# A change to a kernel

A Trainium2 kernel in raw Bass. Each change is traced through the code before it is run; then its result is given, and at the end why.

## The inputs

From the reference program:

~~~python
D_MODEL = 1024
BATCH = 1
SEQ = 256
DEPTH = 2
HEAD_DIM = 64
ROPE_THETA = 10000.0
EPS = 1e-6
Q_BLOCK = 128
A_HEADS = 4
MOBA_BLOCK = 256
MOBA_TOPK = 3
B_HEADS = 8
B_KV_HEADS = 2
WINDOW = 128
C_HEADS = 4
C_HALF = HEAD_DIM // 2
N_BRANCH = 3
D_FF = 2816
CONV_W = 3
A_W = A_HEADS * HEAD_DIM
B_QW = B_HEADS * HEAD_DIM
B_KVW = B_KV_HEADS * HEAD_DIM
C_W = C_HEADS * HEAD_DIM
IN_SIZES = (A_W, A_W, A_W, B_QW, B_KVW, B_KVW, C_W, C_W, C_W, N_BRANCH * D_MODEL)
IN_COLS = sum(IN_SIZES)
SPLIT_POINTS = tuple(np.cumsum(IN_SIZES)[:-1].tolist())
RWKV_HEADS = 8
RWKV_HEAD_DIM = 64
RWKV_WIDTH = RWKV_HEADS * RWKV_HEAD_DIM
DECAY_LORA = 64
AAA_LORA = 64
GATE_LORA = 128
RWKV_GN_EPS = 64e-5
RWKV_COLS = 3 * RWKV_WIDTH + DECAY_LORA + AAA_LORA + GATE_LORA
CONF_WIDTH = 256
CONF_CONV_WIDTH = 31
CONF_COLS = 2 * CONF_WIDTH
SHORT_WIDTH = 256
SHORT_CONV_WIDTH = 3
SHORT_COLS = 3 * SHORT_WIDTH
N_BRANCHES = 3
GATE_COLS = N_BRANCHES * D_MODEL
N_EXPERTS = 8
TOP_K = 2
def setup_inputs(seed=0):
    out = dict(first_inputs(seed))
    for name, value in second_inputs(seed + 1).items():
        if name != "x":
            out[name + "_2"] = value
    return out
def setup_inputs(seed=0):
    import zlib
    import numpy as np
    out = dict(_drawn_inputs(seed))
    spreads = {}
    factors = {'qn_a': 7.883,
     'kn_a': 8.0,
     'qn_b': 8.0,
     'kn_b': 8.0,
     'sinks': 7.046,
     'qn_c': 3.396,
     'kn_c': 3.256,
     'subln': 3.274,
     'conv_b': 4.725,
     'rwkv_w2_2': 8.0,
     'rwkv_a0_2': 5.546,
     'rwkv_k_k_2': 43.535,
     'rwkv_k_a_2': 7.489,
     'rwkv_ln_g_2': 30.483,
     'rwkv_ln_b_2': 29.517,
     'conf_dw_b_2': 5.206,
     'conf_ln_g_2': 21.696,
     'conf_ln_b_2': 23.408}
    for name, (base, spread) in spreads.items():
        noise = np.random.default_rng([zlib.crc32(name.encode()), seed]).standard_normal(out[name].shape)
        drawn = base * np.exp(spread * noise) if base else spread * noise
        out[name] = __import__('jax').numpy.asarray(drawn.astype(out[name].dtype))
    for name, factor in factors.items():
        out[name] = (out[name] * factor).astype(out[name].dtype)
    return out
~~~

## The kernel

This version passes the check below. Parts that the changes do not touch are left out, as marked.

~~~python
from contextlib import ExitStack
import numpy as np
import concourse.bass as bass
from concourse import mybir
F32 = mybir.dt.float32
F32R = mybir.dt.float32r
ALU = mybir.AluOpType
ACT = mybir.ActivationFunctionType
AX = mybir.AxisListType
P = 128
SEQ = 256
TB = SEQ // P
D = 1024
KT = D // P
DEPTH = 2
# ... lines 16 to 19 left out
UNIT = 2048
# ... lines 21 to 36 left out
FFN = 3 * FJ
MIX2_0 = DEPTH * LAYER1
FFN_0 = MIX2_0 + MIX2
# ... lines 40 to 42 left out
RING = 4
# ... lines 44 to 46 left out
SPLIT = 3
# ... lines 48 to 54 left out
BRANCHES = {"b1": [(c, b) for c in range(4) for b in (0, 1, 2)],
            "b2": [(0, 1), (0, 2), (1, 1), (1, 2), (0, 0), (1, 0)] + [(c, b) for c in (2, 3) for b in (1, 2, 0)]}
# ... lines 57 to 87 left out
    def done(self, *key):
        self.now += 1
        self.steps[key] = (self.kind, self.now - self.start)
        return self.sem, 1
# ... lines 92 to 98 left out
    def of(self, *key):
        return self.sem, self._value(*(self.steps.get(key) or self.known.get(key, ("once", 1))))
# ... lines 101 to 115 left out
def emit(nc, known, stream, par_d, cst_d, rows_d, x_d, out_d, n_stages):
    ctx = ExitStack()
    with ctx:
# ... lines 119 to 123 left out
        ring = sb("ring", RING * UNIT)
        ring_at = nc.sbuf_base - 4 * RING * UNIT
        par = sb("par", PAR.size)
        cst = sb("cst", CST.size)
        norm_rows = sb("norm_rows", 2 * D)
        group_rows = sb("group_rows", 2 * 512)
        xres = sb("xres", TB * D)
        xT = sb("xT", KT * SEQ)
        xT_at = nc.sbuf_base - 4 * KT * SEQ
        gates = sb("gates", 24 * SEQ)
        yT = sb("yT", KT * SEQ)
        small = sb("small", 512)
        mh = sb("minus_half", 1)
        Z = sb("Z", 21504)
        z_at = nc.sbuf_base - 4 * 21504
        def rounded(name, at, width, base=None):
            return nc.alloc_sbuf_tensor_at(name, [P, width], F32R, offset=(z_at if base is None else base) + 4 * at)[:, :]
        w_hi, w_lo = rounded("w_hi", 0, SPLIT * UNIT), rounded("w_lo", SPLIT * UNIT, SPLIT * UNIT)
        x_hi, x_lo = (rounded(n, a, KT * SEQ).rearrange("p (k n) -> p k n", k=KT)
                      for n, a in (("x_hi", 13440), ("x_lo", 15488)))
        h_hi, h_lo = (rounded(n, a, 1024).rearrange("p (b c n) -> p b c n", b=2, c=2)
                      for n, a in (("h_hi", 17536), ("h_lo", 18560)))
        in_hi = rounded("in_hi", 17408, 2 * UNIT)
# ... lines 147 to 152 stand in the diff
            return w[:, (n % SPLIT) * UNIT:(n % SPLIT + 1) * UNIT]
        banks = [ctx.enter_context(nc.psum_tensor(f"bank{i}", [P, 512], F32))[:, :] for i in range(8)]
        def pr(name, i=0, n=1):
            a, _ = PAR.at[name]
            return par[:, a + i:a + i + n]
        def ct(name, i=0, n=None):
            a, w = CST.at[name]
            return cst[:, a + i:a + (w if n is None else i + n)]
        small_at = {}
        def sm(name, width):
            if name not in small_at:
                used = sum(w for _, w in small_at.values())
                assert used + width <= 512
                small_at[name] = (used, width)
            a, w = small_at[name]
            return small[:, a:a + w]
        T = steps("matmul_done")
        A = steps("scalar_done")
        V = steps("vector_done")
        G = steps("pool_done")
        s_head = ctx.enter_context(nc.semaphore("head_loaded"))
        s_const = ctx.enter_context(nc.semaphore("const_loaded"))
        s_par = ctx.enter_context(nc.semaphore("par_loaded"))
# ... lines 176 to 179 left out
        s_slot = [ctx.enter_context(nc.semaphore(f"slot{i}_loaded")) for i in range(RING)]
        s_moe_slot = [ctx.enter_context(nc.semaphore(f"moe_slot{i}_loaded")) for i in range(MOE_RING)]
        block = ctx.enter_context(nc.Block())
        def slot(u):
            return ring[:, (u % RING) * UNIT:(u % RING + 1) * UNIT]
        def slot_lo(u):
            return ring_lo[:, (u % RING) * UNIT:(u % RING + 1) * UNIT]
        def loaded(u):
            return s_slot[u % RING], 16 * (u // RING + 1)
        def moe_slot(i):
            return slot(i % MOE_RING)
# ... lines 191 to 207 left out
        def attention_schedule():
            out, gate = [], 0
            for t in range(len(JOBS) + 3):
# ... lines 211 to 221 left out
                elif gate and t % 2 == 0 and 9 + 5 + gate - 1 + 2 < N_IN1:
                    out.append(("split", 9 + 5 + gate - 1 + 2))
# ... lines 224 to 226 left out
        class Filler:
            def __init__(self, half, whole):
                self.half, self.whole, self.pos = half, whole, 0
            def __call__(self, halves):
                for _ in range(halves):
                    n = 7 + self.pos // 2
                    if n < N_IN2:
                        self.half(n, self.pos % 2)
# ... lines 235 to 253 left out
        xk = xT.rearrange("p (k n) -> p k n", k=KT)
# ... lines 255 to 266 left out
        xe_hi, xe_lo = (rounded(n, a, KT * P).rearrange("p (k n) -> p k n", k=KT)
                        for n, a in (("xe_hi", 13440), ("xe_lo", 14464)))
        hT_hi, hT_lo = (rounded(n, a, 512).rearrange("p (b n) -> p b n", b=2) for n, a in (("hT_hi", 15488), ("hT_lo", 16000)))
# ... lines 270 to 307 left out
        def _(sp):
# ... lines 309 to 314 left out
            for u in range(n_main):
                if u >= RING:
                    split = any(f <= u - RING < f + FFN for f in ffn_starts)
                    sp.wait_ge(*(V.of("lo", u - RING) if split else T.of("unit", u - RING)))
                sp.dma_start(slot(u), stream[u]).then_inc(s_slot[u % RING], 16)
# ... lines 320 to 322 left out
            if n_stages == 4:
# ... lines 324 to 327 left out
                def turn(n, peeled, expert, next_expert):
                    where["turn"] = n
                    for i in range(2, FFN + 2):
                        if i < FFN:
                            if i - MOE_RING >= 2:
                                sp.wait_ge(*V.of("moe_lo", i - MOE_RING))
                            elif i == 2:
                                sp.wait_ge(*(T.of("unit", last_unit(2)) if peeled else V.before("moe_lo", FFN - 1)))
# ... lines 336 to 343 left out
                for i in range(2):
                    sp.wait_ge(*T.of("unit", last_unit(i)))
# ... lines 346 to 360 left out
        def _(pe):
# ... lines 362 to 377 left out
            def rows(src, w, first, last):
                wv = w.rearrange("p (c n) -> p c n", c=2)
                for c in range(2):
                    for tb in range(TB):
                        for half in range(2):
                            r = mm(banks[2 * tb + half], src(c)[:, tb * P:(tb + 1) * P],
                                   wv[:, c, half * 512:(half + 1) * 512], start=(first and c == 0),
                                   stop=(last and c == 1))
                return r
            def features_split(bank, w, x):
                for c in range(2):
                    for k in range(KT):
                        at = slice(k * 256 + c * P, k * 256 + (c + 1) * P)
                        for a, b in ((0, 0), (0, 1), (1, 0)):
                            r = mm(bank[:, c * SEQ:(c + 1) * SEQ], w[a][:, at], x[b][:, k, :],
                                   start=(k == 0 and a == b), stop=(k == KT - 1 and a == 1))
                return r
# ... lines 395 to 401 left out
            def ffn_parts(n):
                return (part(w_hi, n), part(w_lo, n)), (x_hi, x_lo)
            def rows_split(j, n):
                for c in range(2):
                    for tb in range(TB):
                        for half in range(2):
                            for a, b in ((h_hi, w_hi), (h_lo, w_hi), (h_hi, w_lo)):
                                r = mm(banks[2 * tb + half], a[:, j % 2, c, tb * P:(tb + 1) * P],
                                       part(b, n)[:, c * D + half * 512:c * D + (half + 1) * 512],
# ... lines 411 to 413 left out
            def project(l, blk, splits, u0, last_ready):
                for n in range(N_PROJ):
                    pe.wait_ge(*loaded(u0 + n))
                k_at = [0, splits[0], splits[0] + splits[1]]
                late = BRANCHES[blk][-1][1]
                for n, (c, b) in enumerate(BRANCHES[blk]):
# ... lines 420 to 424 left out
                    for half in range(2):
                        for k in range(k_at[b], k_at[b] + splits[b]):
                            wv = slot(u0 + k // 2).rearrange("p (c n) -> p c n", c=2)
                            col = (2 * c + half) * P
                            r = mm(bank[:, half * SEQ:(half + 1) * SEQ], wv[:, k % 2, col:col + P], yk[:, k, :],
                                   start=(k == k_at[b]), stop=(k == k_at[b] + splits[b] - 1))
                    r.then_inc(*T.done("branch", blk, l, n))
                for n in range(N_PROJ):
                    T.steps[("unit", u0 + n)] = T.steps[("branch", blk, l, 11)]
            def project_out(l, blk, u0):
                for n in range(N_OUT):
                    u = u0 + n
                    pe.wait_ge(*loaded(u))
                    pe.wait_ge(*V.of("merged", blk, l, 11))
                    at = 8 * BRANCHES[blk][0][1] + 2 * n
                    rows(lambda c: gk[:, at + c, :], slot(u), n == 0, n == N_OUT - 1).then_inc(*T.done("unit", u))
            def block1(l):
                u0 = l * LAYER1
# ... lines 443 to 445 left out
                def unit(n):
                    u = u0 + n
                    pe.wait_ge(*(G if n >= POOL_SPLIT else V).of("lo", u))
                    if n == 0:
                        pe.wait_ge(*V.of("x_lo", "b1", l))
                    if n >= 4:
                        pe.wait_ge(*A.of("in1", l, n - 4))
                    product = tokens_split if n in (2, 8) else features_split
                    product(banks[4 + n % 4], (in_half(n), slot_lo(u)), (x1_hi, x1_lo)).then_inc(*T.done("unit", u))
                for n in range(9):
                    unit(n)
# ... lines 457 to 463 left out
                for i, (c, m) in enumerate(QK_PAIRS):
                    w = m * SEQ
                    ones = "ones64" if c < 9 else "ones32"
                    if i < 5:
                        unit(9 + i)
# ... lines 469 to 476 left out
                for kind, n in SCHED:
                    if kind == "gate":
                        unit(9 + n)
# ... lines 480 to 519 left out
                project(l, "b1", (2, 4, 2), u0 + N_IN1, lambda: pe.wait_ge(*V.of("cnormed", l)))
                project_out(l, "b1", u0 + N_IN1 + N_PROJ)
                turn_wide(wide, "f1", l, [V.of("normed", "f1", l, tb) for tb in range(TB)])
                f0 = u0 + N_IN1 + N_PROJ + N_OUT
                for (kind, j), n in FFN_UNIT.items():
                    u = f0 + n
                    pe.wait_ge(*V.of("lo", u))
                    if n == 0:
                        pe.wait_ge(*V.of("x_lo", "f1", l))
# ... lines 529 to 531 left out
                    else:
                        if j >= 2:
                            pe.wait_ge(*V.of("conv", kind, l, j - 2))
                        r = features_split(banks[4 + 2 * (j % 2) + (kind == "up")], *ffn_parts(n))
                    r.then_inc(*T.done("unit", u))
                    T.same((kind, l, j), ("unit", u))
# ... lines 538 to 544 left out
            def swiglu():
                for (kind, j), n in FFN_UNIT.items():
                    u = FFN_0 + n
                    pe.wait_ge(*V.of("lo", u))
                    if n == 0:
                        pe.wait_ge(*V.of("x_lo", "f2", 0))
# ... lines 551 to 553 left out
                    else:
                        if j >= 2:
                            pe.wait_ge(*V.of("dense_hidden", j - 2))
                        r = features_split(banks[4 + 2 * (j % 2) + (kind == "up")], *ffn_parts(n))
                    r.then_inc(*T.done("unit", u))
                    T.same(("dense_" + kind, j), ("unit", u))
            def rwkv(l, fill, conformer):
# ... lines 561 to 576 left out
                for x, src, ready in ((2, v_, V.of("shift", l, 5)), (0, b_, V.of("bn", l)), (1, k_, V.of("kt", l))):
# ... lines 578 to 671 left out
                        pe.wait_ge(*V.of("us", l, c))
                        for t in range(4):
                            dst, two = banks[3][:, t * P:(t + 1) * P], slice(t * P, (t + 1) * P)
                            mm(dst, tm[ch, 0, p, two], us[ch, two], start=True, stop=False)
                            r = mm(dst, tm[ch, 1, p, two], tm[ch, 2, p, two], start=False, stop=True)
                        r.then_inc(*T.done("s", l, c))
                        for t in range(4):
                            dst = banks[2][ch, t * P:(t + 1) * P]
                            if c:
                                mm(dst, r_[:, t, tc_], state[:, t, :], start=True, stop=False)
                            for x in range(2):
                                d, hv = dst[:, x * HD:(x + 1) * HD], slice(t * P + x * HD, t * P + (x + 1) * HD)
                                mm(d, gram[:, 4 * x + t, 128 + 64 * cc:192 + 64 * cc], us[:, hv], start=(c == 0), stop=False)
                                r = mm(d, gram[:, 4 * x + t, 384 + 64 * cc:448 + 64 * cc], tm[:, 2, p, hv],
                                       start=False, stop=(c == 0 or x == 1))
                        r.then_inc(*T.done("o", l, c))
                for tb in range(TB):
                    r = mm(banks[tb], pg[:, tb * P:(tb + 1) * P], pr(f"g2{l}", 0, 512), start=True, stop=True)
                r.then_inc(*T.done("outgate", l))
            def mixer(l, u0):
                ready = [V.of("final_x", DEPTH - 1) if l == 0 else V.of("x2", 0, tb) for tb in range(TB)]
                turn_wide(xr, "b2", l, ready)
                def half(n, c):
# ... lines 695 to 711 stand in the diff
                    if step == 0:
                        pe.wait_ge(*V.of("confconv", l))
                        pe.wait_ge(*A.of("in2", l, fill.next_unit() - 4))
                    else:
                        pe.wait_ge(*A.of("confsq", l))
                    src = (ctmp, conf)[step]
                    for i in range(2):
                        r = mm(bank[:, step * SEQ:(step + 1) * SEQ], ct("mean256"), src[:, i, :], start=(i == 0),
                               stop=(i == 1))
                    r.then_inc(*T.done(("confmean", "confvar")[step], l))
                    if step:
                        pe.wait_ge(*A.of("confrms", l))
                rwkv(l, fill, conformer)
                fill(99)
                pe.wait_ge(*A.of("confy", l))
                pe.wait_ge(*V.of("shorty", l))
                for n in range(N_IN2 - 4, N_IN2):
                    pe.wait_ge(*A.of("in2", l, n))
                def turn_rwkv():
                    pe.wait_ge(*V.of("gated", l))
                    for t in range(4):
                        for tb in range(TB):
                            r = nc.tensor.transpose(banks[t // 2][:, (t % 2) * SEQ + tb * P:(t % 2) * SEQ + (tb + 1) * P],
# ... lines 735 to 737 left out
                project(l, "b2", (4, 2, 2), u0 + N_IN2, turn_rwkv)
                project_out(l, "b2", u0 + N_IN2 + N_PROJ)
# ... lines 740 to 742 left out
            if n_stages >= 3:
                mixer(0, MIX2_0)
                swiglu()
            if n_stages == 4:
                mixer(1, MIX2_1)
                pe.wait_ge(*A.of("xT", "f2", 1))
                pe.wait_ge(*V.of("xT", "f2", 1))
# ... lines 750 to 769 left out
                def scatter(tb, out):
                    for half in range(2):
                        r = mm(out[half], pickT[:, tb * P:(tb + 1) * P], y_m[:, half * 512:(half + 1) * 512],
                               start=True, stop=True)
                    return r
                def turn(n, peeled):
                    where["turn"] = n
                    def up(kind, j):
# ... lines 778 to 782 left out
                        for k in range(KT):
                            for a, b in ((xe_hi, w_hi), (xe_lo, w_hi), (xe_hi, w_lo)):
                                r = mm(banks[4 + (kind == "up")][:, 0:256], a[:, k, :], part(b, i)[:, k * 256:(k + 1) * 256],
# ... lines 786 to 798 left out
                    def down(j):
# ... lines 800 to 805 left out
                        for c in range(2):
                            for half in range(2):
                                for a, b in ((hT_hi, w_hi), (hT_lo, w_hi), (hT_hi, w_lo)):
                                    r = mm(banks[half], a[:, j % 2, c * P:(c + 1) * P],
                                           part(b, i)[:, c * D + half * 512:c * D + (half + 1) * 512],
# ... lines 811 to 852 left out
        def _(sc):
            act_ = nc.scalar.activation
            def xT_out(tag, l, gain):
                for k in (0, 1, 4, 5):
                    sc.wait_ge(*T.of("turned", tag, l, k | 1))
                    src = banks[k // 2][:, (k % 2) * SEQ:(k % 2 + 1) * SEQ]
                    act_(xk[:, k, :], src, ACT.Copy, scale=pr(gain, k) if gain else 1.0)\
                        .then_inc(*A.done("xT", tag, l))
            def x_hi_out(tag, l, gain, dst=x_hi):
                for k in range(KT):
                    sc.wait_ge(*T.of("turned", tag, l, k | 1))
                    act_(dst[:, k, :], banks[k // 2][:, (k % 2) * SEQ:(k % 2 + 1) * SEQ], ACT.Copy,
                         scale=pr(gain, k) if gain else 1.0).then_inc(*A.done("x_hi", tag, l, k))
            def ffn_split(f0, n):
                sc.wait_ge(*loaded(f0 + n))
                if n >= SPLIT:
                    sc.wait_ge(*T.of("unit", f0 + n - SPLIT))
                act_(part(w_hi, n), slot(f0 + n), ACT.Copy).then_inc(*A.done("hi", f0 + n))
# ... lines 871 to 882 left out
            def block1(l):
                u0 = l * LAYER1
# ... lines 885 to 887 left out
                def split(n):
                    if n < N_IN1:
                        sc.wait_ge(*loaded(u0 + n))
                        if n >= 2:
                            sc.wait_ge(*T.of("unit", u0 + n - 2))
                        act_(in_half(n), slot(u0 + n), ACT.Copy).then_inc(*A.done("hi", u0 + n))
                split(0)
                if l == 0:
                    sc.wait_ge(s_head, 32)
                x_hi_out("b1", l, f"attn_norm{l}", x1_hi)
                split(1)
                sc.wait_ge(*V.of("lamsum", l))
                act_(sm("lamexp", 2), sm("lamsum", 2), ACT.Exp).then_inc(*A.done("lamexp", l))
                def unit(n):
                    u = u0 + n
                    bank = banks[4 + n % 4]
                    sc.wait_ge(*T.of("unit", u))
                    if n == 0 and l:
                        sc.wait_ge(*V.of("merged", "b1", l - 1, 11))
                    if n in (2, 8):
                        c = 0 if n == 2 else 384
                        act_(vtm[:, :, c:c + 256], bank.rearrange("p (b n) -> p b n", b=TB), ACT.Copy)\
                            .then_inc(*A.done("in1", l, n))
                    elif n == 5:
                        act_(qk[:, 8 * SEQ:9 * SEQ], bank[:, 0:SEQ], ACT.Copy).then_inc(*A.done("q8", l))
                        act_(squares[:, 8 * SEQ:9 * SEQ], bank[:, 0:SEQ], ACT.Square).then_inc(*A.done("square", l, 8))
                        act_(msk[:, 0, 0:SEQ], bank[:, SEQ:2 * SEQ], ACT.Copy).then_inc(*A.done("in1", l, n))
                    elif n < 9:
                        c = QK_TILES[2 * n]
                        act_(squares[:, c * SEQ:(c + 2) * SEQ], bank, ACT.Square).then_inc(*A.done("square", l, c + 1))
                        act_(qk[:, c * SEQ:(c + 2) * SEQ], bank, ACT.Copy).then_inc(*A.done("in1", l, n))
                    else:
                        func, scale = (ACT.Copy, 1.0) if n < 14 else (ACT.Exp, -1.0)
                        act_(gk[:, 2 * (n - 9):2 * (n - 9) + 2, :], bank.rearrange("p (b n) -> p b n", b=2), func,
                             scale=scale).then_inc(*A.done("in1", l, n))
                for n in range(9):
                    split(n + 2)
                    unit(n)
                    if n == 7:
                        sc.wait_ge(*T.of("vb", l))
                        act_(vtm[:, :, 256:384], banks[3][:, 0:SEQ].rearrange("p (b n) -> p b n", b=TB), ACT.Copy)\
                            .then_inc(*A.done("vb", l))
                for i, (c, m) in enumerate(QK_PAIRS):
                    if i < 5:
                        split(11 + i)
                        unit(9 + i)
# ... lines 934 to 942 left out
                for kind, n in SCHED:
                    if kind == "gate":
                        unit(9 + n)
                    if kind == "split":
                        split(n)
                    if kind in ("gate", "split"):
# ... lines 949 to 965 left out
                    elif kind == "turn" and br != "c0":
# ... lines 967 to 970 left out
                        act_(probT[:, n % 2, :], banks[2][:, 0:384], ACT.Copy).then_inc(*A.done("probT", l, n))
                    elif kind == "value" and br != "c0" and JOBS[n][3] == 64:
# ... lines 973 to 977 left out
                        act_(yk[:, ot, :], banks[3][:, 0:SEQ], ACT.Copy).then_inc(*A.done("y", l, ot))
# ... lines 979 to 983 left out
                for n in range(2):
                    ffn_split(u0 + N_IN1 + N_PROJ + N_OUT, n)
                rms_sums("f1", l, [V.of("x_out", "b1", l)])
                x_hi_out("f1", l, f"mlp_norm{l}")
                def evacuate(kind, j):
# ... lines 989 to 995 left out
                    if j == 0:
                        sc.wait_ge(*T.of("unit", u0 + N_IN1 + N_PROJ + N_OUT - 1))
# ... lines 998 to 1000 left out
                             ACT.Identity, scale=pr(f"conv_w{l}", 2 * 44 + ch), bias=pr(f"conv_b{l}", ch))\
                            .then_inc(*A.done("tap2", kind, l, j))
                    if kind == "up":
                        sc.wait_ge(*V.of("conv", "gate", l, j))
                        act_(act[:, j % 2, :], flat(cg[:, j % 2, :, :]), ACT.Silu).then_inc(*A.done("silu1", l, j))
                with_splits(u0 + N_IN1 + N_PROJ + N_OUT, evacuate)
            def swiglu():
                def evacuate(kind, j):
                    if kind == "gate":
                        sc.wait_ge(*T.of("dense_gate", j))
                        if j >= 2:
                            sc.wait_ge(*V.of("dense_hidden", j - 2))
                        act_(act[:, j % 2, :], banks[4 + 2 * (j % 2)], ACT.Silu).then_inc(*A.done("dense_silu", j))
                with_splits(FFN_0, evacuate)
            def layer_norm_sums(tag, l, ready):
                for tb in range(TB):
                    sc.wait_ge(*ready[tb])
                    if tb:
                        sc.wait_ge(*A.last())
                    act_(lnjunk, xr[:, tb, :], ACT.Copy, accum_out=sm("lnsum", 2)[:, tb:tb + 1])\
                        .then_inc(*A.done("lnsum", tag, l, tb))
                for tb in range(TB):
                    sc.wait_ge(*V.of("negmean", tag, l))
                    sc.wait_ge(*A.last())
# ... lines 1025 to 1030 stand in the diff
                    bank = banks[4 + n % 4]
                    bv = bank.rearrange("p (b n) -> p b n", b=2)
                    sc.wait_ge(*T.of("unit", u))
                    if n == 0 and l:
                        sc.wait_ge(*T.of("unit", FFN_0 + FFN - 1))
                    if n == 0 and l == 0:
                        sc.wait_ge(*V.of("conv", "up", DEPTH - 1, FJ - 1))
                    if n < 7:
                        for c in range(2):
                            act_(rkv[:, 2 * n + c, :], bank[:, c * SEQ:(c + 1) * SEQ], ACT.Identity,
                                 scale=sm(f"omu{l}", 14)[:, 2 * n + c:2 * n + c + 1]).then_inc(*A.done("unshift", l, n))
                    elif n == 8:
                        act_(conf[:, 2:4, :], bv, ACT.Sigmoid).then_inc(*A.done("in2", l, n))
                    elif n < 12:
                        dst = conf[:, 0:2, :] if n == 7 else short[:, 2 * (n - 9):2 * (n - 9) + 2, :]
                        act_(dst, bv, ACT.Copy).then_inc(*A.done("in2", l, n))
                    else:
# ... lines 1048 to 1053 stand in the diff
                act_(pg, pg, ACT.Sigmoid).then_inc(*A.done("pg", l))
                act_(wa[0:64, :], wa[0:64, :], ACT.Tanh).then_inc(*A.done("tanh", l))
                for x, dst, bias in ((0, t0, f"w0{l}"), (1, aa, f"a0{l}")):
                    sc.wait_ge(*T.of("lora", l, x))
                    for t in range(4):
                        act_(dst[:, t, :], banks[2 * x + t // 2][:, (t % 2) * SEQ:(t % 2 + 1) * SEQ], ACT.Sigmoid,
                             bias=pr(bias, t)).then_inc(*A.done("sig" if x == 0 else "aa", l))
                for t in range(4):
                    act_(t3[:, t, :], k_[:, t, :], ACT.Square, scale=pr(f"k_k{l}", t)).then_inc(*A.done("kksq", l))
                fill(START_FILL[0])
                sc.wait_ge(*V.of("kkms", l))
                act_(flat(t3), flat(t3), ACT.Sqrt).then_inc(*A.done("kknorm", l))
                sc.wait_ge(*V.of("cum", l))
                act_(flat(ep), flat(t1), ACT.Exp, scale=-KAPPA).then_inc(*A.done("ep", l))
                sc.wait_ge(*G.of("cumex", l))
                act_(flat(t2), flat(t2), ACT.Exp, scale=-KAPPA).then_inc(*A.done("ex", l))
                sc.wait_ge(*A.of("ep", l))
                act_(flat(t1), flat(t1), ACT.Exp, scale=KAPPA).then_inc(*A.done("en", l))
                fill(START_FILL[1])
                for n, x in enumerate((2, 2, 0, 0, 1, 1)):
                    sc.wait_ge(*T.of("tm", l, n))
                    act_(tm[:, x, n % 2, :], banks[2 + n % 2], ACT.Copy).then_inc(*A.done("tm", l, n))
                fill(START_FILL[2])
                for p in range(TB):
                    fill(GRAM_FILL)
                    for lv in range(5):
                        for g in range(2):
                            sc.wait_ge(*T.of("lev", l, p, lv, g))
                            act_(flat(lev[:, 4 * g:4 * g + 4, :]), banks[2 * g], ACT.Copy)\
# ... lines 1083 to 1092 left out
                    for cc in range(2):
# ... lines 1094 to 1096 left out
                        act_(xs[ch, :], banks[0][ch, :], ACT.Copy).then_inc(*A.done("xs", l, c))
                        fill(CHUNK_FILL)
                        sc.wait_ge(*T.of("o", l, c))
                        act_(rwo[ch, p, :], banks[2][ch, :], ACT.Copy).then_inc(*A.done("o", l, c))
# ... lines 1101 to 1106 left out
                for t in range(2):
                    act_(yk[:, 2 * t:2 * t + 2, :], banks[t].rearrange("p (b n) -> p b n", b=2), ACT.Copy)\
# ... lines 1109 to 1114 left out
                (x_hi_out if l == 0 else xT_out)("f2", l, None)
# ... lines 1116 to 1118 left out
            if n_stages >= 3:
                mixer(0, MIX2_0)
                swiglu()
                layer_norm_sums("ln2", 0, [V.of("res2", 0, tb) for tb in range(TB)])
            if n_stages == 4:
                mixer(1, MIX2_1)
                for i in range(2):
                    sc.wait_ge(*moe_loaded(i, 0))
                    act_(part(w_hi, i), moe_slot(i), ACT.Copy).then_inc(*A.done("first_hi", i))
# ... lines 1128 to 1132 left out
                for i in range(2):
                    act_(flat(xe_hi[:, 4 * i:4 * i + 4, :]), banks[2 + i], ACT.Copy).then_inc(*A.done("xe0", i))
                def turn(n, peeled):
                    where["turn"] = n
                    order = ffn_order()
                    def hT(j):
# ... lines 1139 to 1143 left out
                        act_(hT_hi[:, j % 2, :], banks[6][:, 0:256], ACT.Copy).then_inc(*A.done("hT", j))
                    if peeled:
                        act_(y_m[:, 0:1], ct("ones", 0, 1), ACT.Copy).then_inc(*A.done("y"))
                    else:
                        sc.wait_ge(*T.before("scattered", 1))
                        sc.wait_ge(*T.before("moe_down", FJ - 1))
                        act_(y_m[:, 0:512], banks[0], ACT.Copy).then_inc(*A.done("y"))
                    for i in range(2, FFN + 2):
                        sc.wait_ge(*(moe_loaded(i, n) if i < FFN else moe_loaded(i - FFN, n + 1)))
                        if i >= SPLIT:
                            sc.wait_ge(*T.of("moe_unit", i - SPLIT))
                        elif not peeled:
                            sc.wait_ge(*T.before("moe_unit", i + FFN - SPLIT))
                        at = i % FFN
                        act_(part(w_hi, at), moe_slot(at), ACT.Copy).then_inc(*A.done("moe_hi", at))
                        kind, j = order[i - 2]
                        if kind == "gate":
# ... lines 1161 to 1168 left out
                            if j == 9:
                                sc.wait_ge(*T.of("pickT"))
                                sc.wait_ge(*T.of("scattered", 1))
                                act_(pickT, banks[7][:, 0:256], ACT.Copy).then_inc(*A.done("pickT"))
                        if (kind, j) == ("down", FJ - 2):
                            sc.wait_ge(*T.of("gather"))
                            for x in range(2):
                                act_(flat(xe_hi[:, 4 * x:4 * x + 4, :]), banks[2 + x], ACT.Copy).then_inc(*A.done("xe", x))
# ... lines 1177 to 1185 left out
                act_(y_m[:, 0:512], banks[0], ACT.Copy).then_inc(*A.done("last_y"))
                layer_norm_sums("ln2", 1, [V.of("res2", 1, tb) for tb in range(TB)])
        @block.vector
        def _(ve):
# ... lines 1190 to 1192 left out
            def xT_out(tag, l, gain):
                for k in (2, 3, 6, 7):
                    ve.wait_ge(*T.of("turned", tag, l, k | 1))
                    src = banks[k // 2][:, (k % 2) * SEQ:(k % 2 + 1) * SEQ]
                    if gain:
                        v.tensor_scalar(xk[:, k, :], src, pr(gain, k), None, ALU.mult).then_inc(*V.done("xT", tag, l))
                    else:
                        v.tensor_copy(xk[:, k, :], src).then_inc(*V.done("xT", tag, l))
            def x_lo_out(tag, l, gain, hi=x_hi, lo=x_lo):
                for k in range(KT):
                    ve.wait_ge(*A.of("x_hi", tag, l, k | 1))
                    v.scalar_tensor_tensor(out=lo[:, k, :], in0=banks[k // 2][:, (k % 2) * SEQ:(k % 2 + 1) * SEQ],
                                           scalar=pr(gain, k) if gain else 1.0, in1=hi[:, k, :].bitcast(F32),
                                           op0=ALU.mult, op1=ALU.subtract).then_inc(*V.done("x_lo", tag, l))
            def ffn_split(f0, n):
                ve.wait_ge(*A.of("hi", f0 + n))
                if n >= SPLIT:
                    ve.wait_ge(*T.of("unit", f0 + n - SPLIT))
                v.tensor_tensor(part(w_lo, n), slot(f0 + n), part(w_hi, n).bitcast(F32), ALU.subtract)\
                    .then_inc(*V.done("lo", f0 + n))
# ... lines 1213 to 1217 left out
            def hidden_parts(h, j, key):
# ... lines 1219 to 1223 left out
                v.tensor_tensor(flat(h_lo[:, j % 2, :, :]), h, flat(h_hi[:, j % 2, :, :]).bitcast(F32), ALU.subtract)\
# ... lines 1225 to 1233 left out
            def residual(tag, l, last):
                ve.wait_ge(*last)
                for tb in range(TB):
                    for half in range(2):
                        d = xr[:, tb, half * 512:(half + 1) * 512]
                        v.tensor_tensor(d, d, banks[2 * tb + half], ALU.add).then_inc(*V.done("x_out", tag, l))
# ... lines 1240 to 1249 left out
            def block1(l):
                u0 = l * LAYER1
# ... lines 1252 to 1257 left out
                def split(n):
                    if n < N_IN1:
                        u = u0 + n
                        ve.wait_ge(*A.of("hi", u))
                        v.tensor_tensor(slot_lo(u), slot(u), in_half(n).bitcast(F32), ALU.subtract).then_inc(*V.done("lo", u))
                split(0)
                ve.wait_ge(*T.of("turned", "b1", l, KT - 1))
                x_lo_out("b1", l, f"attn_norm{l}", x1_hi, x1_lo)
# ... lines 1266 to 1276 left out
                split(1)
                lam_init = 0.8 - 0.6 * float(np.exp(-0.3 * l))
                ve.wait_ge(*A.of("lamexp", l))
                v.scalar_tensor_tensor(out=sm("neglam", 1), in0=sm("lamexp", 2)[:, 1:2], scalar=-lam_init,
                                       in1=sm("lamexp", 2)[:, 0:1], op0=ALU.add, op1=ALU.subtract)\
# ... lines 1282 to 1285 left out
                for n in range(2, POOL_SPLIT):
                    split(n)
# ... lines 1288 to 1319 left out
                for kind, n in SCHED:
                    if kind == "gate":
                        pend.append(n)
                    if kind in ("gate", "split"):
# ... lines 1324 to 1376 left out
                for n in range(2):
                    ffn_split(u0 + N_IN1 + N_PROJ + N_OUT, n)
                residual("b1", l, T.of("unit", u0 + N_IN1 + N_PROJ + N_OUT - 1))
                rms_apply("f1", l)
                x_lo_out("f1", l, f"mlp_norm{l}")
# ... lines 1382 to 1400 left out
                with_splits(u0 + N_IN1 + N_PROJ + N_OUT, evacuate)
# ... lines 1402 to 1410 left out
                        hidden_parts(h, j, (("dense_hidden", j), ("dense_down", j - 2)))
                with_splits(FFN_0, evacuate)
            def layer_norm(tag, l, out_key):
                ve.wait_ge(*A.of("lnsum", tag, l, 1))
                v.tensor_scalar(sm("negmean", 2), sm("lnsum", 2), -1.0 / D, None, ALU.mult).then_inc(*V.done("negmean", tag, l))
                ve.wait_ge(s_norm_rows, 16 * (2 * l + (2 if tag == "ln2" else 1)))
                own()
                for tb in range(TB):
                    v.scalar_tensor_tensor(out=lnx[:, tb, :], in0=xr[:, tb, :], scalar=sm("negmean", 2)[:, tb:tb + 1],
                                           in1=norm_rows[:, 0:D], op0=ALU.add, op1=ALU.mult).then_inc(*V.done("lnx", tag, l))
                ve.wait_ge(*A.of("lnsq", tag, l, 1))
                v.tensor_scalar(sm("ms", 2), sm("lnsq", 2), 1.0 / D, LN_EPS, ALU.mult, ALU.add)\
                    .then_inc(*V.done("lnvar", tag, l))
                ve.wait_ge(*G.of("lnrstd", tag, l))
                own()
                for tb in range(TB):
                    v.scalar_tensor_tensor(out=xr[:, tb, :], in0=lnx[:, tb, :], scalar=sm("rstd", 2)[:, tb:tb + 1],
                                           in1=norm_rows[:, D:2 * D], op0=ALU.mult, op1=ALU.add)\
                        .then_inc(*V.done(out_key, l, tb))
            def mixer(l, u0):
                if l == 0:
                    for i in range(DEPTH):
                        v.tensor_scalar(sm(f"omu{i}", 14), pr(f"mu{i}", 0, 14), -1.0, 1.0, ALU.mult, ALU.add)\
# ... lines 1434 to 1444 stand in the diff
                        v.scalar_tensor_tensor(out=d, in0=banks[4 + n % 4][:, c * SEQ:(c + 1) * SEQ - 1],
                                               scalar=pr(f"mu{l}", 2 * n + c), in1=d, op0=ALU.mult, op1=ALU.add)\
                            .then_inc(*V.done("shift", l, n))
                own()
                for t in range(4):
                    v.tensor_scalar(kk[:, t, :], k_[:, t, :], pr(f"k_k{l}", t), None, ALU.mult).then_inc(*V.done("kkr", l))
                ve.wait_ge(*A.of("sig", l))
                for t in range(4):
                    v.tensor_tensor_scan(t1[:, t, :], ct("reset"), t0[:, t, :], 0.0, ALU.mult, ALU.add)\
                        .then_inc(*V.done("cum", l))
                for i in range(2):
                    ve.wait_ge(*T.of("kksum", l, 1))
                    v.tensor_scalar(flat(t3)[:, i * 512:(i + 1) * 512], banks[i], 1e-24, None, ALU.max)\
                        .then_inc(*V.done("kkms", l))
                ve.wait_ge(*A.of("kknorm", l))
                v.reciprocal(flat(t3), flat(t3)).then_inc(*V.done("kkrn", l))
                own()
                v.tensor_tensor(flat(kk), flat(kk), flat(t3), ALU.mult).then_inc(*V.done("kk", l))
                own()
                ve.wait_ge(*A.of("ex", l))
                v.tensor_tensor(flat(a_), flat(kk), flat(t2), ALU.mult).then_inc(*V.done("at", l))
                v.tensor_tensor(flat(kk), flat(kk), flat(aa), ALU.mult).then_inc(*V.done("ka", l))
                own()
# ... lines 1468 to 1516 left out
                def group_norm_start(tb):
# ... lines 1518 to 1525 left out
                    v.tensor_tensor(og, og, grow(mean, [P, 8, HD], 2), ALU.subtract).then_inc(*V.done("gcent", l))
# ... lines 1527 to 1564 left out
                for p in range(TB):
# ... lines 1566 to 1580 left out
                    for lv in range(5):
# ... lines 1582 to 1593 left out
                        if p == 1:
# ... lines 1595 to 1599 left out
                            if lv == 2:
                                ve.wait_ge(*T.of("confmean", l))
                                v.tensor_tensor(ctmp, ctmp, grow(conf_bank[:, 0:SEQ], [P, 2, SEQ], 1), ALU.subtract)\
# ... lines 1603 to 1634 left out
                merge("b2", l)
# ... lines 1636 to 1638 left out
                ve.wait_ge(*T.of("unit", u0 + MIX2 - 1))
                for tb in range(TB):
                    for half in range(2):
                        d = xr[:, tb, half * 512:(half + 1) * 512]
                        v.scalar_tensor_tensor(out=d, in0=d, scalar=ALPHA, in1=banks[2 * tb + half], op0=ALU.mult,
# ... lines 1644 to 1646 left out
                (x_lo_out if l == 0 else xT_out)("f2", l, None)
            for l in range(min(DEPTH, n_stages)):
                block1(l)
            if n_stages >= 3:
                mixer(0, MIX2_0)
                swiglu()
                ve.wait_ge(*T.of("dense_down", FJ - 1))
                for tb in range(TB):
                    for half in range(2):
                        d = xr[:, tb, half * 512:(half + 1) * 512]
                        v.scalar_tensor_tensor(out=d, in0=d, scalar=ALPHA, in1=banks[2 * tb + half], op0=ALU.mult,
# ... lines 1658 to 1660 left out
            if n_stages == 4:
                mixer(1, MIX2_1)
                for i in range(2):
                    ve.wait_ge(*A.of("first_hi", i))
                    v.tensor_tensor(part(w_lo, i), moe_slot(i), part(w_hi, i).bitcast(F32), ALU.subtract)\
# ... lines 1666 to 1716 left out
                def xe_low(ready, key):
                    for i in range(2):
                        ve.wait_ge(*A.of(ready, i))
                        v.tensor_tensor(flat(xe_lo[:, 4 * i:4 * i + 4, :]), banks[2 + i],
                                        flat(xe_hi[:, 4 * i:4 * i + 4, :]).bitcast(F32), ALU.subtract).then_inc(*V.done(key))
# ... lines 1722 to 1749 left out
                def turn(n, peeled):
                    where["turn"] = n
                    order = ffn_order()
                    def accumulate(tb):
                        ve.wait_ge(*T.of("scattered", tb))
                        for half in range(2):
                            d = moe_acc[:, tb, half * 512:(half + 1) * 512]
                            if peeled:
                                v.memset(d, 0.0).then_inc(*V.done("acc", tb))
                            else:
                                v.tensor_tensor(d, d, banks[2 + half], ALU.add).then_inc(*V.done("acc", tb))
                    def hT(j):
                        ve.wait_ge(*A.of("hT", j))
                        v.tensor_tensor(hT_lo[:, j % 2, :], banks[6][:, 0:256], hT_hi[:, j % 2, :].bitcast(F32), ALU.subtract)\
# ... lines 1764 to 1769 left out
                    for i in range(2, FFN + 2):
                        at = i % FFN
                        ve.wait_ge(*A.of("moe_hi", at))
                        v.tensor_tensor(part(w_lo, at), moe_slot(at), part(w_hi, at).bitcast(F32), ALU.subtract)\
# ... lines 1774 to 1806 left out
                for tb in range(TB):
                    ve.wait_ge(*T.of("last_scattered", tb))
                    for half in range(2):
                        d = moe_acc[:, tb, half * 512:(half + 1) * 512]
                        v.tensor_tensor(d, d, banks[2 + 4 * tb + half], ALU.add).then_inc(*V.done("last_acc", tb))
# ... lines 1812 to 1819 left out
        def _(po):
# ... lines 1821 to 1829 left out
            def block1(l):
# ... lines 1831 to 1844 left out
                def split(n):
                    u = l * LAYER1 + n
                    po.wait_ge(*A.of("hi", u))
                    g.tensor_tensor(slot_lo(u), slot(u), in_half(n).bitcast(F32), ALU.subtract).then_inc(*G.done("lo", u))
                for i in range(len(QK_PAIRS)):
                    if i < 5:
                        split(11 + i)
# ... lines 1852 to 1856 left out
                for kind, n in SCHED:
                    if kind == "gate":
                        gate(n)
                    if kind == "split":
                        split(n)
# ... lines 1862 to 1872 left out
            def mixer(l, u0):
# ... lines 1874 to 1878 left out
                g.tensor_tensor(flat(t2), flat(t1), flat(t0), ALU.subtract).then_inc(*G.done("cumex", l))
# ... lines 1880 to 1913 left out
            if n_stages >= 3:
                mixer(0, MIX2_0)
# ... lines 1916 to 1925 left out
def constants():
# ... lines 1927 to 1933 left out
    for dim in (64, 32):
        half = dim // 2
        rot = np.zeros((P, P), f)
        for m in range(P):
            if m % dim < half:
                rot[m + half, m] = -1.0
            else:
                rot[m - half, m] = 1.0
        c[f"rot{dim}"] = rot
        inv = (f(1.0) / np.power(f(10000.0), np.arange(0, dim, 2, dtype=f) / f(dim))).astype(f)
        ang = np.arange(SEQ, dtype=f)[None, :] * inv[np.arange(P) % half][:, None]
# ... lines 1945 to 1955 left out
    def level(n, lo, hi):
        return ((lo // (2 * n) == hi // (2 * n)) & (lo % (2 * n) < n) & (hi % (2 * n) >= n)).astype(f)
# ... lines 1958 to 1971 left out
def features_units(w):
    return w.reshape(KT, P, -1, 256).transpose(2, 1, 0, 3).reshape(-1, P, UNIT)
def rows_units(w):
    return w.reshape(-1, 2, P, D).transpose(0, 2, 1, 3).reshape(-1, P, UNIT)
HEAD_ORDER = [(h // 2) + 4 * (h % 2) for h in range(8)]
def lay_out(x):
    stream, par = np.empty((N_UNITS, P, UNIT), np.float32), {}
# ... lines 1979 to 2044 left out
~~~

## The check

Each version is built for the chip and then run in the instruction-level simulator with its race detector on. The run must end, and the outputs must be finite and agree with the reference within bounds. A version can fail by a data race, a semaphore race, a deadlock, NaN or inf, wrong values, a read of memory that it has not written, or a refusal by the build. The simulator fills memory that was never written with NaN and refuses most reads of bytes that still belong to an earlier tile.

## Change 1, to the kernel above

~~~diff
--- before.py
+++ after.py
@@ -147,6 +147,7 @@
         ring_lo = rounded("ring_lo", 0, RING * UNIT, ring_at)
         x1_hi, x1_lo = (rounded(n, a, KT * SEQ, base).rearrange("p (k n) -> p k n", k=KT)
                         for n, a, base in (("x1_hi", 0, xT_at), ("x1_lo", 10368, None)))
+        mix_hi = rounded("mix_hi", 6144, SPLIT * UNIT)
         def in_half(n):
             return in_hi[:, (n % 2) * UNIT:(n % 2 + 1) * UNIT]
         def part(w, n):
@@ -695,17 +696,21 @@
                     u = u0 + n
                     if c == 0:
                         pe.wait_ge(*loaded(u))
-                        if n == 0:
-                            pe.wait_ge(*A.of("xT", "b2", l))
-                            pe.wait_ge(*V.of("xT", "b2", l))
                         if n >= 4:
                             pe.wait_ge(*(V.of("shift", l, n - 4) if n - 4 < 7 else A.of("in2", l, n - 4)))
                     r = features(banks[4 + n % 4], slot(u), l, (c,))
                     if c:
                         r.then_inc(*T.done("unit", u))
                 for n in range(7):
-                    for c in range(2):
-                        half(n, c)
+                    pe.wait_ge(*V.of("lo", u0 + n))
+                    if n == 0:
+                        pe.wait_ge(*V.of("x_lo", "b2", l))
+                    if n >= 4:
+                        pe.wait_ge(*V.of("shift", l, n - 4))
+                    features_split(banks[4 + n % 4], (part(mix_hi, n), slot_lo(u0 + n)), (x_hi, x_lo))\
+                        .then_inc(*T.done("unit", u0 + n))
+                pe.wait_ge(*A.of("xT", "b2", l))
+                pe.wait_ge(*V.of("xT", "b2", l))
                 fill = Filler(half, lambda n: None)
                 def conformer(step):
                     bank = banks[4 + fill.next_unit() % 4]
@@ -1025,6 +1030,17 @@
                     act_(lnjunk, xr[:, tb, :], ACT.Square, bias=sm("negmean", 2)[:, tb:tb + 1],
                          accum_out=sm("lnsq", 2)[:, tb:tb + 1]).then_inc(*A.done("lnsq", tag, l, tb))
             def mixer(l, u0):
+                def split(n):
+                    sc.wait_ge(*loaded(u0 + n))
+                    if n >= SPLIT:
+                        sc.wait_ge(*T.of("unit", u0 + n - SPLIT))
+                    act_(part(mix_hi, n), slot(u0 + n), ACT.Copy).then_inc(*A.done("hi", u0 + n))
+                if l == 0:
+                    sc.wait_ge(*T.of("unit", MIX2_0 - 1))
+                for n in range(2):
+                    split(n)
+                x_hi_out("b2", l, None)
+                sc.wait_ge(*V.of("x_lo", "b2", l))
                 xT_out("b2", l, None)
                 def unit(n):
                     u = u0 + n
@@ -1048,6 +1064,8 @@
                         act_(gk[:, 2 * (n - 12):2 * (n - 12) + 2, :], bv, ACT.Sigmoid).then_inc(*A.done("in2", l, n))
                 sc.wait_ge(*V.of("omu", l))
                 for n in range(7):
+                    if n + 2 < 7:
+                        split(n + 2)
                     unit(n)
                 fill = Filler(lambda n, c: None, unit)
                 sc.wait_ge(*V.of("shift", l, 6))
@@ -1434,11 +1452,20 @@
                             .then_inc(*V.done("omu", i))
                         v.tensor_scalar(sm(f"oka{i}", 4), pr(f"k_a{i}", 0, 4), -1.0, 1.0, ALU.mult, ALU.add)\
                             .then_inc(*V.done("oka", i))
+                def split(n):
+                    u = u0 + n
+                    ve.wait_ge(*A.of("hi", u))
+                    v.tensor_tensor(slot_lo(u), slot(u), part(mix_hi, n).bitcast(F32), ALU.subtract).then_inc(*V.done("lo", u))
                 own()
                 for buf in (xs, us):
                     v.memset(buf, 0.0).then_inc(*V.done("zeroed"))
+                split(0)
+                x_lo_out("b2", l, None)
                 xT_out("b2", l, None)
+                split(1)
                 for n in range(7):
+                    if n + 2 < 7:
+                        split(n + 2)
                     ve.wait_ge(*A.of("unshift", l, n))
                     for c in range(2):
                         d = rkv[:, 2 * n + c, 1:SEQ]
~~~

### Trace

1. The diff, hunk by hunk.
- Hunk 1: new F32R alias `mix_hi`, Z columns 6144 to 12287, three parts of 2048.
- Hunk 2 (PE `mixer`): units 0..6 use `features_split` on `part(mix_hi, n)`, `slot_lo`, `x_hi`, `x_lo`, banks 4..7. New waits on `V "lo"` and `V "x_lo"`; the `V "shift"` wait is kept; the two `xT` waits move behind the loop.
- Hunk 3 (ACT `mixer`): `split(n)` copies `slot(u0+n)` to `part(mix_hi, n)`; `x_hi_out("b2")` reads banks 0..3; a wait on `V "x_lo"` precedes `xT_out`.
- Hunk 4 (ACT): `split(n + 2)` before `unit(n)`, n = 0..4.
- Hunk 5 (DVE `mixer`): `split(n)` writes `slot_lo(u)`; `x_lo_out("b2")` before `xT_out`; `split(n + 2)` in the shift loop.

2. Space and aliases. 12288 is below 21504, so `mix_hi` is inside Z. It has the range of `w_lo`, `rounded("w_lo", SPLIT * UNIT, SPLIT * UNIT)`, and contains `x1_lo` (10368 to 12415) in part. Part 0 is 6144..8191, part 1 is 8192..10239, part 2 is 10240..12287. `x_hi` is 13440..15487 and `x_lo` 15488..17535. The places of `rkv`, `xs`, `us`, `wide`, `lnx`, `lnjunk` and `moe_acc` are in lines that are left out.

3. Operand legality. ACT writes F32R from an F32 slot, each operand in SBUF, 128 partitions, 2048 wide. The DVE subtraction has two SBUF inputs starting at partition 0, so they start in the same quadrant. Its output `slot_lo(u)` overlaps `slot(u)` exactly, element for element. `x_lo_out` has one PSUM input and an immediate scalar 1.0 for `gain` None. Each matmul output is 256 fp32 columns, within a bank.

4. Can `split(0)` and `split(1)` overwrite `w_lo` bytes still being read? For l = 0, `sc.wait_ge(*T.of("unit", MIX2_0 - 1))` names the last FFN unit of layer 1, a `T.done("unit", u)` of `block1`. The Trainium skill (PSUM — Partial Sum Buffer) states that matmuls start and complete in program order, so all earlier reads of `w_lo` are finished. DVE wrote each part before `V "lo"`, which PE waited on.

5. The same question for l = 1. No wait stands before `split(0)` except `loaded`. ACT has just run `layer_norm_sums("ln2", 0, [V.of("res2", 0, tb) ...])`, and DVE issues the res2 update behind `ve.wait_ge(*T.of("dense_down", FJ - 1))`. So ACT is past the last down product of `swiglu`, the final consumer of the hidden values. `split(2)` comes after `x_hi_out`, later still. The printed chain closes it.

6. `x_hi` and `x_lo`, write after read. ACT writes `x_hi[:, k]` after `T.of("turned", "b2", l, k | 1)`. That turn follows all FFN matmuls on PE, so the old readers are done. DVE writes `x_lo[:, k]` after `A "x_hi" k | 1`. The tail of `x_lo` (17408..17535) overlaps `in_hi`, last read in `block1`, before the turn. PE reads both after `V.of("x_lo", "b2", l)`, whose key holds the last `done`, k = 7, and that implies `x_hi` 7.

7. Banks 0..3: can ACT and DVE meet in one bank? The Trainium skill (PSUM — Partial Sum Buffer) counts two readers on one bank as a collision.
- `x_lo_out` k = 0, 1 reads bank 0 after `x_hi` 1, when ACT has left bank 0. For k = 6, 7 it reads bank 3 after `x_hi` 7.
- ACT `xT_out` reads banks 0 and 2 (k = 0, 1, 4, 5) only after `sc.wait_ge(*V.of("x_lo", "b2", l))`.
- DVE `xT_out` reads banks 1 and 3 (k = 2, 3, 6, 7), after it has waited for `x_hi` 7.
The two `xT_out` sets are disjoint. PE writes banks 0..3 again only in `rwkv`, behind the moved `xT` waits.

8. Waits removed from PE for units 0..6. `loaded(u)` is replaced by the chain loaded, `A "hi"`, `V "lo"`. The n >= 4 wait is kept: n = 4 waits `shift` 0, n = 6 waits `shift` 2, and `shift` follows `unshift`, so both readers of `banks[4 + n % 4]` are done. Unit 7 in `half` still waits on `shift` 3. It reads `xk` behind the `xT` waits, and both keys are still produced.

9. Reuse of `mix_hi`. Splits 3, 4, 5, 6 take parts 0, 1, 2, 0 and wait on `T "unit"` 0, 1, 2, 3. Unit n - 3 waited on `V "lo"` n - 3, so the DVE read of that part is complete too.

10. Ring slots. SP refills slot u % 4 after `T.of("unit", u - RING)`, since mixer units are not FFN units. That unit follows the ACT read and the DVE rewrite of the slot. The DVE write to `slot_lo(u)` follows the ACT read through `A "hi"`. Keys `"hi"` and `"lo"` at `u0 + n` are new stream indices and overwrite no other key.

11. Is there a cycle? ACT order: s0, s1, x_hi, xT, s2, u0, s3, u1, s4, u2, s5, u3, s6, u4, u5, u6. DVE order: s0, x_lo, xT, s1, s2, shift0, s3, shift1, and so on to s6, shift4, shift5, shift6.
- ACT's wait on `x_lo` needs DVE s0 (hi 0, issued) and `x_hi` (issued). The wait on `omu` is met earlier still.
- PE unit 0 needs lo 0 and `x_lo`; unit 1 needs lo 1, after DVE `xT`, which needs only the turn.
- ACT s4 needs load 4, which needs T unit 0, and T unit 1. ACT s6 needs T units 2 and 3; unit 3 needs lo 3, which follows shift0 and hi 3, both earlier.
- PE unit 6 needs lo 6 and shift 2; DVE s6 needs hi 6, issued before u4.
- For l = 0 the wait on T unit `MIX2_0 - 1` depends on DVE and ACT work of `block1`, already issued.
Every wait points backwards.

12. Values. `features_split` slices `k * 256 + c * P`, matching `features_units` (k major, 256 columns). It sums hi·hi, hi·lo and lo·hi; the dropped lo·lo term is second order. `start` is set at k = 0 for (0, 0) only. The c = 1 start clears bits of the bank after the c = 0 group has finished, and data stays. The body of `features` and the meaning of its argument `l` are left out. `xT_out("b2", l, None)` carries no gain, and neither do the new parts.

13. Neighbours. In DVE, `own()` precedes the memsets of `xs` and `us`; these run unordered with ACT's splits 0 and 1 and `x_hi_out`, so an overlap with parts 0 and 1 of `mix_hi` or with `x_hi` would race. ACT s0 for l = 1 also precedes the end of DVE `layer_norm`, which uses `lnx`. `rkv` is written from u0 on while `mix_hi` is live. Their offsets are not printed.

14. Weighing. The printed lines show no missing order, no cycle and no illegal operand. The riskiest new access is ACT's write of `part(mix_hi, 0)` over `w_lo`, closed by `sc.wait_ge(*T.of("unit", MIX2_0 - 1))` for l = 0 and by the res2 chain for l = 1. A race through an unprinted alias in Z remains possible but is not shown. The forecast is a pass.

Verdict before the run: it passes the check (chance of passing: 62 in 100).

### Result

The version passed the check.

## Why change 1 passed

A near version failed with a data race:

~~~text
PsumBankConflict: PSUM bank conflict (core 0): Activation READ(bank0) and the earlier DVE READ(bank0) both use PSUM bank 0, partitions 0-31, and nothing orders them: the earlier instruction is DVE instruction #883 and engine Activation is only synchronized with DVE instructions through #874.
[cut]
~~~

From that version to this one:

~~~diff
--- before.py
+++ after.py
@@ -1041,4 +1041,5 @@
                     split(n)
                 x_hi_out("b2", l, None)
+                sc.wait_ge(*V.of("x_lo", "b2", l))
                 xT_out("b2", l, None)
                 def unit(n):
~~~

The tightest place is PSUM banks 0..3 after the b2 turn. The change adds two readers, ACT's `x_hi_out("b2", l, None)` and DVE's `x_lo_out("b2", l, None)`, ahead of the old `xT_out` calls. DVE reads bank 0 for k = 0, 1. ACT's `xT_out` reads bank 0 again for k = 0, 1 and bank 2 for k = 4, 5; its own waits are on `T.of("turned", ...)` alone.

The line `sc.wait_ge(*V.of("x_lo", "b2", l))` orders them: the key holds the last `done`, k = 7, so ACT waits out all eight DVE reads.

The near version lacks just that line and failed with `Activation READ(bank0) and the earlier DVE READ(bank0)`: DVE #883 unordered, ACT synchronized through #874. The pair is likely `x_lo_out` and ACT's `xT_out`; the message names no function.

The rule comes from the Trainium skill (PSUM — Partial Sum Buffer): two engines on one bank and quadrant collide, read against read included. The message agrees. Before the change the two `xT_out` calls were safe by disjoint banks, 0 and 2 for ACT, 1 and 3 for DVE. A chip run: not run.

The trace in hindsight. The forecast was right. Step 7 decided it: it asked whether ACT and DVE meet in banks 0..3 and closed ACT's `xT_out` with the wait whose absence fails the near version. Step 14 ranked the `mix_hi` write as the riskiest access; the near run points at the bank 0 reads, and a version without `T.of("unit", MIX2_0 - 1)` is not run. Steps 2 and 13 (offsets in Z), 5 (the res2 `done` line), 6 (the `turn_wide` body) and 12 (the `features` body) rested on left-out lines. The pass settles, for the simulator, the alias doubts of step 13 and the value doubt of step 12.

To carry over. When a change adds a reader of PSUM banks that ACT and DVE had divided between them, list each engine's banks per read. Check that every bank now read by both has a wait between the two engines, since read against read also conflicts.
